# A change to a kernel

A Trainium2 kernel in raw Bass. Each change is traced through the code before it is run; then its result is given, and at the end why.

## The inputs

From the reference program:

~~~python
D_MODEL = 1024
BATCH = 1
SEQ = 256
DEPTH = 2
CHUNK = 64
N_META = 16
D_MIX = D_MODEL
D_POOL = D_MIX // 4
D_CONV = D_MIX // 4
D_RET = D_MIX - D_POOL - D_CONV
POOL_WINDOWS = (2, 4, 8, 16)
N_POOL_GROUPS = len(POOL_WINDOWS)
POOL_GROUP = D_POOL // N_POOL_GROUPS
CONV_WIDTH = 31
RET_HEADS = 4
RET_HEAD_DIM = D_RET // RET_HEADS
ROPE_BASE = 10000.0
D_FF = ((8 * D_MODEL // 3 + 63) // 64) * 64
D_IN = D_POOL + 2 * D_CONV + 4 * D_RET
DEEPNORM_ALPHA = (2.0 * DEPTH) ** 0.25
DEEPNORM_BETA = (8.0 * DEPTH) ** -0.25
LN_EPS = 1e-5
HEAD_DIM = 64
Q_BLOCK = 128
EPS = 1e-6
NEG_INF = -1e30
A_HEADS = 8
A_PATTERNS = ((128, 1), (512, 4), (2048, 16))
B_HEADS = 4
B_DK = 64
B_DV = 128
B_GATE_RANK = 16
B_GATE_TAU = 16.0
B_CHUNK = 64
C_HEADS = 8
C_KV_HEADS = 2
C_WINDOW = 128
D_HEADS = 8
D_Q_RANK = 384
D_KV_RANK = 256
D_NOPE = 64
D_ROPE = 32
D_V = 64
D_FF_2 = -(-8 * D_MODEL // (3 * 256)) * 256
L0_IN = sum(L0_IN_SIZES)
L0_MIX = A_HEADS * HEAD_DIM + B_HEADS * B_DV
def setup_inputs(seed=0):
    out = dict(first_inputs(seed))
    for name, value in second_inputs(seed + 1).items():
        if name != "x":
            out[name + "_2"] = value
    return out
def setup_inputs(seed=0):
    import zlib
    import numpy as np
    out = dict(_drawn_inputs(seed))
    spreads = {}
    factors = {'conv_db': 3.476,
     'conv_ln_b': 6.91,
     'norm_ffn_post_2': 3.329,
     'gla_norm_2': 3.473,
     'mla_q_norm_2': 8.0,
     'mla_kv_norm_2': 7.509}
    for name, (base, spread) in spreads.items():
        noise = np.random.default_rng([zlib.crc32(name.encode()), seed]).standard_normal(out[name].shape)
        drawn = base * np.exp(spread * noise) if base else spread * noise
        out[name] = __import__('jax').numpy.asarray(drawn.astype(out[name].dtype))
    for name, factor in factors.items():
        out[name] = (out[name] * factor).astype(out[name].dtype)
    return out
~~~

## The kernel

This version passes the check below. Parts that the changes do not touch are left out, as marked.

~~~python
from contextlib import ExitStack
import numpy as np
import concourse.bass as bass
from concourse import mybir
F32 = mybir.dt.float32
F32R = mybir.dt.float32r
I32 = mybir.dt.int32
ALU = mybir.AluOpType
ACT = mybir.ActivationFunctionType
AX = mybir.AxisListType
P = 128
D = 1024
KD = D // P
META = 16
SEQ = 256
T = META + SEQ
LAYERS = 2
FT = 22
# ... lines 19 to 21 left out
HEADS = 4
# ... lines 23 to 25 left out
UP_BLOCKS = 2 * KD
# ... lines 27 to 37 left out
BRANCH_FFN, BRANCH_MIX = 0.5 / ALPHA, 1.0 / ALPHA
# ... lines 39 to 41 left out
V_LN, V_PSC, V_CDB, V_CG, V_CB, V_GN, V_DW = 0, 48, 50, 52, 54, 56, 60
NV = V_DW + 2 * TAPS
U_ING, U_INB, U_RMS, U_GATEB, U_GLAN, U_QN, U_KVN = 0, 8, 16, 80, 82, 83, 86
# ... lines 45 to 52 left out
    def next(self, sem, by=1):
        self.skip(sem, by)
        return self.at(sem, 0)
# ... lines 56 to 59 left out
    def value(self, ahead, pairs=0, plus=0):
        return pairs * 2 + (self.c + ahead + plus)
# ... lines 62 to 65 left out
    def wslot(self, ahead):
        return (self.c + ahead + self.flip) % 2
def region(*spans):
    spans = [list(s) for s in spans]
    def take(size):
        size = -(-size // 32) * 32
        for s in spans:
            if s[1] - s[0] >= size:
                s[0] += size
                return s[0] - size
        raise AssertionError((size, spans))
    take.spans = spans
    return take
def pairs_of(eng, n, step, done=2):
# ... lines 80 to 86 left out
def forward(nc, a):
    with ExitStack() as ctx:
# ... lines 89 to 91 left out
        S = SEQ
# ... lines 93 to 111 left out
        g_hi = place("g_hi", [P, FT, T], F32R)
        glo_at = cursor[0]
        g_lo = place("g_lo", [P, FT, T], F32R)
        g_end = cursor[0]
        ones = place("ones", [P, P])
        ident = place("ident", [P, P])
        vec = place("vec", [P, LAYERS, NV])
        uvec = place("uvec", [P, NU])
        sinks = place("sinks", [P, 8])
# ... lines 121 to 146 left out
        one = placer(region((ghi_at + KD * T4, glo_at), (glo_at + KD * T4, g_end), (late_end, limit)))
# ... lines 148 to 172 left out
        table = placer(region((decay_at, rest_at)))
        rel_a = table("rel_a", [P, 2, S])
        logc = table("logc", [P, 2, S])
        rel_c = table("rel_c", [P, 2, S])
        mask_d = table("mask_d", [P, 2, S])
        tril = table("tril", [P, P])
        scan_m = table("scan_m", [P, S])
# ... lines 180 to 185 stand in the diff
        inv_s = table("inv_s", [P, S])
        q2 = table("q2", [P, 2, S])
        tok_s = table("tok_s", [P, 2])
# ... lines 189 to 191 left out
        both = placer(both_at)
        att_s = both("att_s", [P, 2, 2, S + 1])
        att_p = both("att_p", [P, 2, 2, S + 1])
        att_pT = both("att_pT", [P, 2, 4, P])
# ... lines 196 to 199 left out
        odd = placer(region(*both_at.spans))
# ... lines 201 to 220 left out
        qc = odd("qc", [P, 4, S])
        kdup = odd("kdup", [P, 2, S])
        vc = odd("vc", [P, 2, P])
        qd = odd("qd", [P, 8, S])
# ... lines 225 to 230 stand in the diff
            return ctx.enter_context(nc.semaphore(name))
        loaded = [sem(f"raw_loaded{i}") for i in range(2)]
        w_hi_done = sem("w_hi_done")
        w_ready = sem("w_ready")
# ... lines 235 to 237 left out
        chunk_used = sem("chunk_used")
# ... lines 239 to 244 left out
        tables_loaded = sem("tables_loaded")
# ... lines 246 to 311 left out
        mix_ready = sem("mix_ready")
# ... lines 313 to 318 left out
        rt_in = sem("rt_in")
        rt_ready = sem("rt_ready")
# ... lines 321 to 326 stand in the diff
        at_exp = sem("at_exp")
# ... lines 328 to 332 left out
        at_done = sem("at_done")
# ... lines 334 to 351 left out
        c_std = sem("c_std")
# ... lines 353 to 355 left out
        qd_ready = sem("qd_ready")
        qd_copied = sem("qd_copied")
        qd_roped = sem("qd_roped")
        kn_ready = sem("kn_ready")
        kn_copied = sem("kn_copied")
        vd_ready = sem("vd_ready")
        vd_copied = sem("vd_copied")
        kd_ready = sem("kd_ready")
# ... lines 364 to 367 left out
        act_seq = sem("act_seq")
# ... lines 369 to 375 left out
        def half(buf, hd, lo, n):
            return buf[64 * (hd % 2):64 * (hd % 2) + 64, hd // 2, lo:lo + n]
        def both_tiles(row, lo=0):
            return row[:, lo:T].rearrange("p (a n) -> p a n", a=1).broadcast_to([P, 2, T - lo])
        def xk(k):
            return h[:, k, META:T]
        class First:
# ... lines 383 to 388 stand in the diff
            v = u - 1 if u <= start else u - 2
            return v if v >= 0 and unit_banks(v, start)[0] is unit_banks(u, start)[0] else None
# ... lines 391 to 395 left out
        def _(sp):
# ... lines 397 to 400 left out
            sp.dma_start(x_tok[0:META, 2, :], a["x"][2 * P - META:SEQ, :]).then_inc(x_loaded[2], 16)
            sp.dma_start(ident[:], a["ident"]).then_inc(ident_loaded, 16)
            def load(src, blocks, ahead, pairs=0):
                slot = st.slot(ahead)
                sp.wait_ge(w_ready, st.value(ahead, pairs, 1))
                sp.dma_start(raw[:, slot, 0:blocks * P], src).then_inc(loaded[slot], 16)
# ... lines 407 to 443 left out
        def _(pool):
# ... lines 445 to 479 left out
            for l in range(LAYERS):
# ... lines 481 to 489 left out
                residual_sums(2)
# ... lines 491 to 497 stand in the diff
                for u in units:
                    t, b = UNITS[u % UN][0], u % 2
                    pool.wait_ge(at_inv, u + 1)
                    for e in range(2):
                        last = pool.tensor_scalar(att_p[:, b, e, 1:1 + P * (t + 1)],
# ... lines 503 to 514 stand in the diff
        @block.tensor
        def _(pe):
            seen, st, first = Seen(), Stream(), First()
            def mm3(out, w, x, first, last):
                pe.matmul(out, w[0], x[0], start=first, stop=False)
                pe.matmul(out, w[0], x[1], start=False, stop=False)
                return pe.matmul(out, w[1], x[0], start=False, stop=last)
            def wpair(slot, b, n=1):
                return w_hi[:, slot, b * P:(b + n) * P], w_lo[:, slot, b * P:(b + n) * P]
# ... lines 524 to 527 left out
            def chunk_is_split(ahead, pairs=0):
                return st.value(ahead, pairs, 3)
# ... lines 530 to 641 left out
            def ffn(n=T, shifted=0, prelude=False):
                def up(i, j, c=None):
# ... lines 644 to 666 left out
                    last.then_inc(chunk_used, 1)
# ... lines 668 to 672 left out
                    up(i, 1)
# ... lines 674 to 684 stand in the diff
                    lasts[0].then_inc(tile_ready, 1)
                    lasts[1].then_inc(chunk_used, 1)
            def project_out(n=T):
                for c in range(1, OUT_CHUNKS):
                    pe.wait_ge(w_ready, chunk_is_split(c))
                    for e in range(2):
# ... lines 691 to 699 left out
                        last.then_inc(chunk_used if e else tile_ready, 1)
# ... lines 701 to 799 left out
                def scores(hd):
                    for t, (lo, m) in enumerate(KTOK):
                        n = 3 * hd + t
                        if n >= 4:
                            pe.wait_ge(ret_p, seen.at(ret_p, n - 3))
                        pe.matmul(ps[n % 4][0:m, 0:T], kT[:, hd, lo:lo + m], qT[:, hd, :],
                                  start=True, stop=True).then_inc(ret_s, 1)
# ... lines 807 to 855 left out
            def attention(u, units, start, base, q, k, v, ready, v_ready):
# ... lines 857 to 866 left out
                if 0 <= u - 3 < units:
# ... lines 868 to 872 left out
                    if before is not None:
                        pe.wait_ge(at_done, base + before + 1)
# ... lines 875 to 880 left out
                if 0 <= u - 2 < units:
# ... lines 882 to 885 left out
                    if before is not None:
                        pe.wait_ge(at_tc, base + before + 1)
                    for e in range(2):
                        for kt in range(t + 1):
# ... lines 890 to 896 stand in the diff
                          lambda u, hd, t: half(ka, hd, 0, P * (t + 1)),
                          lambda u, hd, kt: va[:, kt, hd * 64:hd * 64 + 64],
                          lambda u: pe.wait_ge(z2_copied, 4 * (u // 2) + 2),
                          lambda u: pe.wait_ge(z2_copied, 4 if u < 4 else 12))
            def between(c):
                if c == 4:
                    pe.wait_ge(z2_copied, 7)
# ... lines 904 to 910 left out
            pe.wait_ge(at_done, UN)
# ... lines 912 to 933 left out
            for hd in range(5):
# ... lines 935 to 946 left out
                if hd:
                    pe.wait_ge(gla_sqd, hd)
                    pe.matmul(ps[hd - 1][:, 0:S], ones[:], g_sq[:, hd - 1, :], start=True, stop=True)\
                        .then_inc(gla_var, 1)
            pe.wait_ge(gla_done, 2)
# ... lines 952 to 982 stand in the diff
                        pe.wait_ge(c_sqd, g + 1)
                        if g:
                            pe.wait_ge(z2_copied, 25 + 6)
                        for k in range(n):
                            last = pe.matmul(ps[4 + g][:, 0:S], ones[:], y[:, k0 + k, 0:S],
# ... lines 988 to 1002 stand in the diff
                                last = mm3(bank[:, t * 2 * P:(t + 1) * 2 * P], hpair(k, t * P, P),
                                           wpair(slot, 2 * k, 2), k == 0, k == KD - 1)
# ... lines 1005 to 1007 left out
                    last.then_inc(chunk_used if e else tile_ready, 1)
# ... lines 1009 to 1012 left out
            pe.wait_ge(z2_copied, 25 + 10)
            def latent(k, lo, n):
                return g_hi[:, k, lo:lo + n], g_lo[:, k, lo:lo + n]
            pe.wait_ge(w_ready, chunk_is_split(0))
            pe.wait_ge(c_ready, 5)
            for j in range(4):
                if j >= 2:
                    pe.wait_ge(kn_copied, j - 1)
# ... lines 1021 to 1053 stand in the diff
                pe.wait_ge(x_ready, k + 1)
                for t in range(2):
                    last = pe.transpose(ps[k][:, t * P:(t + 1) * P], h[:, k, META + t * P:META + (t + 1) * P],
                                        ident[:])
                last.then_inc(out_t, 1)
        @block.scalar
        def _(act):
            seen, st, first = Seen(), Stream(), First()
            def split_next(blocks, pairs=0, ahead=1, spare=False, part=None):
                if blocks:
                    slot, into = st.slot(ahead), w_hi[:, st.wslot(ahead)]
                    if spare:
                        into = wx_hi
                    act.wait_ge(loaded[slot], st.loads(ahead, pairs))
                    if part is not None:
                        act.wait_ge(chunk_used, st.value(ahead, pairs, -1))
                    elif not spare:
                        act.wait_ge(chunk_used, st.value(ahead, pairs))
                    lo = part * blocks // 2 * P if part else 0
                    hi = blocks // 2 * P if part == 0 else blocks * P
                    last = act.activation(into[:, lo:hi], raw[:, slot, lo:hi], ACT.Copy)
                    if part != 0:
                        last.then_inc(w_hi_done, 1)
# ... lines 1077 to 1266 left out
            def mix_split(k, n):
                act.activation(g_hi[:, k, first.lo:n], y[:, k, first.lo:n], ACT.Copy,
                               scale=BRANCH_MIX if n == T else 1.0)\
                    .then_inc(mix_hi, 1)
# ... lines 1271 to 1481 left out
            act.activation(k_tok[:].rearrange("p t j n -> p (t j n)"), ps[7][:, :], ACT.Copy).then_inc(gla_ktc, 1)
            act.wait_ge(at_done, UN)
# ... lines 1484 to 1486 left out
            for hd in range(6):
# ... lines 1488 to 1490 left out
                if 1 <= hd < 5:
                    act.wait_ge(gla_var, hd)
                    act.activation(g_std[:, hd - 1, :], ps[hd - 1][:, 0:S], ACT.Sqrt, scale=1.0 / P,
                                   bias=eps[:, 1:2]).then_inc(gla_std, 1)
                if hd >= 2:
                    act.wait_ge(gla_done, hd - 1)
                    mix_split(4 + hd - 2, S)
            project_out(S)
# ... lines 1499 to 1508 stand in the diff
            for k in range(5):
                last = act.activation(y[:, k, 0:S], cqkv[:, k, :], ACT.Square)
# ... lines 1511 to 1517 stand in the diff
                    last = act.activation(kdup[64 * e:64 * e + 64, kv, :], q2[64 * kv:64 * kv + 64, 1, :], ACT.Copy)
            last.then_inc(kdup_ready, 1)
            split_next(2 * KD, 0, 5)
            for g, width in enumerate((384, 256)):
                act.wait_ge(c_var, g + 1)
# ... lines 1523 to 1529 stand in the diff
                                      scale=tok_s[:, t:t + 1])
            last.then_inc(vc_ready, 1)
            for k in range(5):
# ... lines 1533 to 1585 stand in the diff
            post_norm()
            for k in range(KD):
                act.wait_ge(out_t, k + 1)
                act.activation(x_tok[:, 0:2, k * P:(k + 1) * P],
                               ps[k][:, 0:2 * P].rearrange("p (t n) -> p t n", t=2), ACT.Copy).then_inc(out_c, 1)
        @block.vector
        def _(dve):
            seen, st, first = Seen(), Stream(), First()
            def link(ins):
                ins.then_inc(dve_seq, 1)
                dve.wait_ge(dve_seq, seen.next(dve_seq))
            def split_next(blocks, pairs=0, ahead=1, spare=False):
                if blocks:
                    slot, n = st.slot(ahead), blocks * P
                    hi, lo = (wx_hi, wx_lo) if spare else (w_hi[:, st.wslot(ahead)], w_lo[:, st.wslot(ahead)])
                    dve.wait_ge(w_hi_done, st.value(ahead, pairs, 1))
                    dve.tensor_tensor(lo[:, 0:n], raw[:, slot, 0:n], hi[:, 0:n].bitcast(F32), ALU.subtract)\
                        .then_inc(w_ready, 1)
# ... lines 1604 to 1795 left out
                def take(c):
                    deferred_norm(c, q_ffn[:, c % 2], 2 * (c % 2), ps[2 * c:2 * c + 2], True)
# ... lines 1798 to 1900 left out
            def mix_split(tiles, n):
                lo = first.lo
                for k in tiles:
                    dve.wait_ge(mix_hi, seen.next(mix_hi))
                    dve.scalar_tensor_tensor(g_lo[:, k, lo:n], y[:, k, lo:n], BRANCH_MIX if n == T else 1.0,
                                             g_hi[:, k, lo:n].bitcast(F32), ALU.mult, ALU.subtract)\
                        .then_inc(mix_ready, 1)
# ... lines 1908 to 1936 left out
            for l in range(LAYERS):
# ... lines 1938 to 1953 left out
                def conv_tap(i):
# ... lines 1955 to 1960 left out
                    else:
                        ins = dve.scalar_tensor_tensor(out, u, w, out, ALU.mult, ALU.add)
# ... lines 1963 to 1973 left out
                def take(c):
                    z = 2 * c
                    if c == 2:
                        dve.wait_ge(z_copied, seen.at(z_copied, 2))
                    deferred_norm(c, q_in[:, c % 2], 2 * c, ps[z:z + 2], False)
# ... lines 1979 to 2066 left out
            def logits(u, low, add_bias):
                t, j = UNITS[u % UN]
                b, keys = u % 2, P * (t + 1)
                dve.wait_ge(at_s, u + 1)
                if u >= 2:
                    dve.wait_ge(at_exp, u - 1)
                if low == 0:
                    dve.tensor_copy(att_s[:, b, :, 0], sinks[:, 2 * j:2 * j + 2])
                start = UN if u < UN else 2 * UN
                link(add_bias(unit_banks(u, start), b, t, j, keys))
                dve.tensor_reduce(att_max[:, b, :], att_s[:, b, :, low:1 + keys], AX.X, ALU.max, negate=True)\
                    .then_inc(at_max, 1)
            def inverse(u):
                dve.wait_ge(at_exp, u + 1)
                dve.reciprocal(att_inv[:, u % 2, :], att_sum[:, u % 2, :]).then_inc(at_inv, 1)
            def sloped(rel):
                def add(banks, b, t, j, keys):
                    for e in range(2):
                        last = dve.scalar_tensor_tensor(att_s[:, b, e, 1:1 + keys], rel[:, t, 0:keys],
                                                        2.0 ** -(2 * j + e + 1), banks[e][:, 0:keys],
                                                        ALU.mult, ALU.add)
                    return last
                return add
# ... lines 2090 to 2095 left out
            def causal(banks, b, t, j, keys):
# ... lines 2097 to 2100 left out
            def in_stream(sizes, after, before, then):
                for c in range(len(sizes)):
                    before(c)
                    if c:
# ... lines 2105 to 2111 stand in the diff
                if 2 <= c < UN + 2:
                    logits(c - 2, 1, dilated)
                if 3 <= c < UN + 3:
# ... lines 2115 to 2167 left out
            for i in range(6):
# ... lines 2169 to 2177 left out
                if i >= 2:
                    mix_split((i + 2,), S)
            project_out(S)
            seen.skip(var_ready, 1)
# ... lines 2182 to 2192 stand in the diff
                    dve.wait_ge(chunk_used, st.value(c, 0, 2))
# ... lines 2194 to 2212 stand in the diff
            link(dve.reciprocal(gf[:, :, 0:S], sig[:, :, 0:S]))
            take(4, 0, qc[:, 0, :], scale=dev_s).then_inc(z2_copied, 1)
            for k in range(5):
                g, col = (0, U_QN + k) if k < 3 else (1, U_KVN + k - 3)
                dve.scalar_tensor_tensor(cqkv[:, k, :], cqkv[:, k, :], uvec[:, col:col + 1],
                                         gf[:, g, 0:S], ALU.mult, ALU.mult).then_inc(c_nrm, 1)
            take(4, 1, qc[:, 1, :], scale=dev_s).then_inc(z2_copied, 1)
            for k in range(5):
                dve.wait_ge(c_hi, k + 1)
# ... lines 2222 to 2254 stand in the diff
            post_norm(U_RMS + 56)
def tables():
# ... lines 2257 to 2263 left out
    seen = chunk[:, None] <= chunk[None, :]
# ... lines 2265 to 2270 left out
    ang = (np.arange(T, dtype=np.float32)[:, None] * inv[None, :]).T.astype(f8)
# ... lines 2272 to 2283 left out
    t["rel_c"] = by_tile(np.where((rel >= 0) & (rel <= 127), -rel, -1e30))
    t["mask_d"] = by_tile(np.where(rel >= 0, 0.0, -1e30))
    i = np.arange(P)
    t["tril"] = (i[:, None] <= i[None, :]) & (i[:, None] // 64 == i[None, :] // 64)
    t["scan_m"] = np.tile(np.arange(SEQ) % 64 != 0, (P, 1))
    half = 16
# ... lines 2290 to 2298 stand in the diff
    return w.reshape(k // P, P, n // cols, cols).transpose(2, 1, 0, 3)
# ... lines 2300 to 2318 left out
    return np.stack([g, u], axis=3).reshape(FT, P, UP_BLOCKS * P)
# ... lines 2320 to 2323 left out
def lay_out(i):
# ... lines 2325 to 2339 left out
    a["even_w"] = in_chunks(padded(i["ab_w_in_2"][0], D, 25 * P), EVEN_GROUPS, EVEN_ORDER)
# ... lines 2341 to 2347 stand in the diff
    w = i["mla_w_uq_2"][0].reshape(384, 8, 96)
    w = np.concatenate([w, w[:, :, 80:96], w[:, :, 64:80]], axis=2).reshape(384, 8 * P)
# ... lines 2350 to 2370 left out
        for col, name, n in ((V_PSC, "pool_scale", 2), (V_CDB, "conv_db", 2), (V_CG, "conv_ln_g", 2),
                             (V_CB, "conv_ln_b", 2), (V_GN, "ret_gn_g", 4)):
# ... lines 2373 to 2387 left out
    a["sinks"] = np.tile(i["swa_sinks_2"][0], (P, 1))
# ... lines 2389 to 2405 left out
~~~

## The check

Each version is built for the chip and then run in the instruction-level simulator with its race detector on. The run must end, and the outputs must be finite and agree with the reference within bounds. A version can fail by a data race, a semaphore race, a deadlock, NaN or inf, wrong values, a read of memory that it has not written, or a refusal by the build. The simulator fills memory that was never written with NaN and refuses most reads of bytes that still belong to an earlier tile.

## Change 1, to the kernel above

~~~diff
--- before.py
+++ after.py
@@ -180,6 +180,7 @@
         gup = table("gup", [P, 2, P])
         rcos = table("rcos", [P, S])
         rsin = table("rsin", [P, S])
+        rope_q = table("rope_q", [P, S])
         dev = table("dev", [P, S])
         var_e = table("var_e", [P, S])
         dev_s = table("dev_s", [P, S])
@@ -225,6 +226,13 @@
         kd = odd("kd", [P, 8, S])
         vd = odd("vd", [P, 2, 512])
         rt = odd("rt", [P, 2, S])
+        o_tok = odd("o_tok", [P, 2, 512])
+        o_max = odd("o_max", [P, 4, 8])
+        o_sum = odd("o_sum", [P, 4, 8])
+        o_inv = odd("o_inv", [P, 4, 8])
+        o_sink = odd("o_sink", [P, 2, 8])
+        n_sinks = odd("n_sinks", [P, 8])
+        c_max = odd("c_max", [P, 8, 2])
         cqkv = place("cqkv", [P, 5, S], offset=sq_at)
         ps = [ctx.enter_context(nc.psum_tensor(f"bank{i}", [P, 512], F32)) for i in range(8)]
         def sem(name):
@@ -321,6 +329,18 @@
         kq_ready = sem("kq_ready")
         kdup_ready = sem("kdup_ready")
         vc_ready = sem("vc_ready")
+        od_s = sem("od_s")
+        od_max = sem("od_max")
+        od_exp = sem("od_exp")
+        od_t = sem("od_t")
+        od_tc = sem("od_tc")
+        od_o = sem("od_o")
+        od_norm = sem("od_norm")
+        od_tt = sem("od_tt")
+        od_hi = sem("od_hi")
+        od_lo = sem("od_lo")
+        sink_in = sem("sink_in")
+        sink_exp = sem("sink_exp")
         z2_copied = sem("z2_copied")
         at_s = sem("at_s")
         at_max = sem("at_max")
@@ -383,6 +403,7 @@
             lo = 0
         UNITS = [(t, j) for j in range(4) for t in range(2)]
         UN = len(UNITS)
+        ODD_UNITS = [(p, t, j) for p in range(2) for t in range(2) for j in range(4)]
         def unit_banks(u, start):
             return ps[0:4] if u >= start and u % 2 else ps[4:8]
         def same_banks(u, start):
@@ -491,7 +512,7 @@
                 if l == LAYERS - 1:
                     for dst, name in ((rel_a, "rel_a"), (logc, "logc"), (rel_c, "rel_c"), (mask_d, "mask_d"),
                                       (tril, "tril"), (scan_m, "scan_m"), (gup, "gup"), (rcos, "rcos"),
-                                      (rsin, "rsin")):
+                                      (rsin, "rsin"), (rope_q, "rope_q")):
                         pool.dma_start(dst[:], a[name]).then_inc(tables_loaded, 16)
                 residual_sums(1)
             def divide(units):
@@ -503,12 +524,12 @@
                                                   att_p[:, b, e, 1:1 + P * (t + 1)],
                                                   att_inv[:, b, e:e + 1], None, ALU.mult)
                     last.then_inc(at_norm, 1)
-            for units in (range(UN), range(UN, 3 * UN)):
-                if units[0]:
+            for layer in range(2):
+                if layer:
                     add_tiles(squared, sq, S, KD)
                 else:
                     seen.skip(squared, KD)
-                divide(units)
+                    divide(range(UN))
                 add_tiles(squared, sq, S)
                 add_tiles(squared, sq, S, KD)
                 add_tiles(squared, sq, S)
@@ -674,11 +695,12 @@
                 st.c += FT
                 seen.skip(up_free, FT)
                 ffn_down(n)
-            def project_first(tiles, n=T):
+            def project_first(tiles, n=T, ready=mix_ready):
                 if 0 in tiles:
                     pe.wait_ge(w_ready, chunk_is_split(0))
                 for k in tiles:
-                    pe.wait_ge(mix_ready, seen.next(mix_ready))
+                    if ready is not None:
+                        pe.wait_ge(ready, seen.next(ready))
                     lasts = [mm3(ps[4 + e][:, first.lo:n], wpair(st.wslot(0), e * KD + k), gpair(k, n),
                                  k == 0, k == KD - 1) for e in range(2)]
                 if KD - 1 in tiles:
@@ -890,7 +912,7 @@
                             last = pe.transpose(unit_banks(u, start)[2][:, (2 * e + kt) * P:(2 * e + kt + 1) * P],
                                                 att_p[:, u % 2, e, 1 + kt * P:1 + (kt + 1) * P], ident[:])
                     last.then_inc(at_t, 1)
-            pe.wait_ge(tables_loaded, 16 * 9)
+            pe.wait_ge(tables_loaded, 16 * 10)
             squares_sum(S)
             def step_a(u):
                 attention(u, UN, UN, 0, lambda u, hd, t: half(qa, hd, t * P, P),
@@ -952,31 +974,76 @@
             project_first(range(KD), S)
             project_out(S)
             ffn_s()
-            def step_cd(u):
-                def ready(u):
-                    if u < UN:
-                        pe.wait_ge(z2_copied, 25 + 6 + u // 2 + 1)
-                        pe.wait_ge(kdup_ready, 1)
-                        if u == 0:
-                            pe.wait_ge(c_std, 2)
+            def scores(u):
+                p, t, j = ODD_UNITS[u]
+                if p == 0:
+                    pe.wait_ge(z2_copied, 25 + 6 + j + 1)
+                    pe.wait_ge(kdup_ready, 1)
+                    if u == 0:
+                        pe.wait_ge(c_std, 2)
+                else:
+                    pe.wait_ge(qd_roped, 2 * j + 2)
+                    pe.wait_ge(kd_ready, 1)
+                    pe.wait_ge(kn_copied, 4)
+                if u >= 2:
+                    pe.wait_ge(od_max if u < 10 else od_exp, u - 1)
+                for e in range(2):
+                    hd, out = 2 * j + e, ps[4 + u % 2][:, e * S:e * S + P * (t + 1)]
+                    if p == 0:
+                        last = pe.matmul(out, half(qc, hd, t * P, P),
+                                         kdup[64 * e:64 * e + 64, hd // 4, 0:P * (t + 1)], start=True, stop=True)
                     else:
-                        pe.wait_ge(qd_roped, 2 * (u % UN // 2) + 2)
-                        pe.wait_ge(kd_ready, 1)
-                attention(u, 2 * UN, UN, UN,
-                          lambda u, hd, t: half(qc, hd, t * P, P) if u < UN else qd[0:96, hd, t * P:(t + 1) * P],
-                          lambda u, hd, t: kdup[64 * (hd % 2):64 * (hd % 2) + 64, hd // 4, 0:P * (t + 1)]
-                          if u < UN else kd[0:96, hd, 0:P * (t + 1)],
-                          lambda u, hd, kt: vc[:, kt, (hd // 4) * 64:(hd // 4) * 64 + 64]
-                          if u < UN else vd[:, kt, hd * 64:hd * 64 + 64], ready,
-                          lambda u: pe.wait_ge(vc_ready, 1))
+                        pe.matmul(out, qd[:, hd, t * P:(t + 1) * P], kd[:, hd, 0:P * (t + 1)],
+                                  start=True, stop=False)
+                        last = pe.matmul(ps[4 + u % 2][:, e * S + t * P:e * S + (t + 1) * P], ident[:],
+                                         mask_d[:, t, t * P:(t + 1) * P], start=False, stop=True)
+                last.then_inc(od_s, 1)
+            def transposes(u):
+                t = ODD_UNITS[u][1]
+                pe.wait_ge(od_exp, u + 1)
+                if u >= 2:
+                    pe.wait_ge(od_tc, u - 1)
+                for e in range(2):
+                    for kt in range(t + 1):
+                        o = (e * (t + 1) + kt) * P
+                        last = pe.transpose(ps[6 + u % 2][:, o:o + P], att_p[:, u % 2, e, kt * P:(kt + 1) * P], ident[:])
+                last.then_inc(od_t, 1)
+            def weighted(u):
+                p, t, j = ODD_UNITS[u]
+                pe.wait_ge(od_tc, u + 1)
+                if p == 0:
+                    pe.wait_ge(vc_ready, 1)
+                    pe.wait_ge(z2_copied, 25 + 8)
+                else:
+                    pe.wait_ge(vd_copied, 2)
+                    pe.wait_ge(od_lo, t + 1)
+                for e in range(2):
+                    hd = 2 * j + e
+                    for kt in range(t + 1):
+                        v = vd[:, kt, hd * 64:hd * 64 + 64] if p else vc[:, kt, (hd // 4) * 64:(hd // 4) * 64 + 64]
+                        last = pe.matmul(ps[2 + t][:, hd * 64:hd * 64 + 64], att_pT[:, u % 2, e * (t + 1) + kt, :], v,
+                                         start=kt == 0, stop=kt == t)
+                last.then_inc(od_o, 1)
+            def by_feature(p, t):
+                pe.wait_ge(od_norm, 2 * p + t + 1)
+                for k in range(4):
+                    last = pe.transpose(ps[2 + t][:, k * P:(k + 1) * P], o_tok[:, t, k * P:(k + 1) * P], ident[:])
+                last.then_inc(od_tt, 1)
+            def step(u):
+                if u < 16:
+                    scores(u)
+                if 0 <= u - 2 < 16:
+                    transposes(u - 2)
+                if 0 <= u - 3 < 16:
+                    weighted(u - 3)
             def between(c):
                 if c == 2:
                     pe.wait_ge(sum_in, seen.next(sum_in))
                 elif c == 3:
                     pe.wait_ge(inv_ready, 2)
-                    pe.wait_ge(z2_copied, 25 + 4)
+                    pe.wait_ge(z2_copied, 25 + 2)
                     for t in range(2):
-                        last = pe.matmul(ps[3][:, t:t + 1], inv_s[:, t * P:(t + 1) * P], ones[:, 0:1],
+                        last = pe.matmul(ps[1][:, t:t + 1], inv_s[:, t * P:(t + 1) * P], ones[:, 0:1],
                                          start=True, stop=True)
                     last.then_inc(tok_mm, 1)
                     for g, (k0, n) in enumerate(((0, 3), (3, 2))):
@@ -988,15 +1055,17 @@
                                              start=k == 0, stop=k == n - 1)
                         last.then_inc(c_var, 1)
                 if c >= 4:
-                    step_cd(c - 4)
+                    step(c - 4)
             first_pair()
             for c in range(2, len(ODD_GROUPS)):
                 pe.wait_ge(w_ready, chunk_is_split(c))
                 for e in range(2):
                     z = 2 * c + e
                     if z >= 8:
-                        pe.wait_ge(z2_copied, 25 + (3, 1, 2, 7)[z - 8])
-                    bank, slot = ps[z if z < 8 else z % 3], st.wslot(c)
+                        pe.wait_ge(z2_copied, 25 + (3, 4, 1, 2)[z - 8])
+                    if z == 11:
+                        pe.wait_ge(vc_ready, 1)
+                    bank, slot = ps[z if z < 8 else (2, 3, 0, 1)[z - 8]], st.wslot(c)
                     if ODD_ORDER[z] in ODD_TOKEN:
                         for t in range(2):
                             for k in range(KD):
@@ -1021,33 +1090,41 @@
                 for k in range(2):
                     last = mm3(ps[j % 2][:, 0:S], wpair(st.wslot(0), 8 * k + j), latent(3 + k, 0, S), k == 0, k == 1)
                 last.then_inc(kn_ready, 1)
-            step_cd(2)
+                if j % 2:
+                    step(2 + j // 2)
             for t in range(2):
+                pe.wait_ge(kn_copied, 3 + t)
                 for k in range(2):
-                    last = mm3(ps[2 + t][:, 0:512], latent(3 + k, t * P, P), wpair(st.wslot(0), 8 * k + 4, 4),
+                    last = mm3(ps[t][:, 0:512], latent(3 + k, t * P, P), wpair(st.wslot(0), 8 * k + 4, 4),
                                k == 0, k == 1)
                 last.then_inc(chunk_used if t else vd_ready, 1)
-            step_cd(3)
-            pe.wait_ge(kn_copied, 4)
-            pe.wait_ge(vd_copied, 2)
-            for c in range(2):
-                pe.wait_ge(w_ready, chunk_is_split(1 + c))
-                for e in range(4):
-                    z = 4 * c + e
-                    if z >= 4:
-                        pe.wait_ge(qd_copied, z - 3)
-                    for k in range(3):
-                        last = mm3(ps[z % 4][:, 0:S], wpair(st.wslot(1 + c), 3 * e + k), latent(k, 0, S),
-                                   k == 0, k == 2)
-                    last.then_inc(chunk_used if e == 3 else qd_ready, 1)
-                    if e % 2:
-                        step_cd(4 + z // 2)
+                step(4 + t)
+            for z in range(8):
+                c, e = z // 4, z % 4
+                if e == 0:
+                    pe.wait_ge(w_ready, chunk_is_split(1 + c))
+                if z < 2:
+                    pe.wait_ge(vd_copied, z + 1)
+                else:
+                    pe.wait_ge(qd_roped, z - 1)
+                for k in range(3):
+                    last = mm3(ps[z % 2][:, 0:S], wpair(st.wslot(1 + c), 3 * e + k), latent(k, 0, S), k == 0, k == 2)
+                last.then_inc(chunk_used if e == 3 else qd_ready, 1)
+                if z % 2:
+                    step(6 + z // 2)
+                if z == 5:
+                    by_feature(0, 0)
             st.c += 3
-            pe.wait_ge(qd_copied, 8)
-            for u in range(UN, 2 * UN + 3):
-                step_cd(u)
-            pe.wait_ge(at_done, 3 * UN)
-            project_first(range(KD), S)
+            for u in range(10, 19):
+                step(u)
+                if u == 11:
+                    by_feature(0, 1)
+                if u == 16:
+                    by_feature(1, 0)
+            project_first(range(4), S, None)
+            by_feature(1, 1)
+            pe.wait_ge(od_lo, 4)
+            project_first(range(4, KD), S, None)
             project_out(S)
             ffn_s()
             for k in range(KD):
@@ -1499,10 +1576,25 @@
             new_residual(U_RMS + 16, False, UP_BLOCKS)
             ffn_s(UP_BLOCKS)
             new_residual(U_RMS + 32, True, UP_BLOCKS)
-            SCALE_D = 96 ** -0.5
             seen.skip(z2_copied, 25)
-            def step_cd(u):
-                attention(u, 2 * UN, UN, UN, lambda u: 0 if u < UN else 1, lambda u: 0 if u < UN else 4)
+            def weights(u):
+                p, t, j = ODD_UNITS[u]
+                act.wait_ge(od_max, u + 1)
+                if u >= 2:
+                    act.wait_ge(od_t, u - 1)
+                for e in range(2):
+                    src = ps[4 + u % 2][:, e * S:e * S + P * (t + 1)] if p else att_s[:, u % 2, e, 0:P * (t + 1)]
+                    col = slice(2 * j + e, 2 * j + e + 1)
+                    last = act.activation(att_p[:, u % 2, e, 0:P * (t + 1)], src, ACT.Exp,
+                                          bias=o_max[:, 2 * p + t, col], accum_out=o_sum[:, 2 * p + t, col])
+                last.then_inc(od_exp, 1)
+            def sink_weights(t):
+                act.wait_ge(sink_in, t + 1)
+                act.activation(o_sink[:, t, :], o_sink[:, t, :], ACT.Exp).then_inc(sink_exp, 1)
+            def high_part(p, t):
+                act.wait_ge(od_tt, 2 * p + t + 1)
+                act.activation(g_hi[:, 4 * p:4 * p + 4, t * P:(t + 1) * P],
+                               ps[2 + t][:, :].rearrange("p (k n) -> p k n", n=P), ACT.Copy).then_inc(od_hi, 1)
             split_next(2 * KD, 0, 3)
             split_next(2 * KD, 0, 4)
             act.wait_ge(z2_copied, 25 + 5)
@@ -1511,7 +1603,7 @@
                 if k in (2, 4):
                     last.then_inc(c_sqd, 1)
             act.wait_ge(rt_in, 1)
-            act.activation(rt[64:96, 1, :], q2[96:128, 0, :], ACT.Copy).then_inc(rt_ready, 1)
+            act.activation(rt[64:128, 1, :], q2[0:64, 0, :], ACT.Copy).then_inc(rt_ready, 1)
             act.wait_ge(kq_ready, 1)
             for kv in range(2):
                 for e in range(2):
@@ -1523,7 +1615,7 @@
                 act.activation(sig[:, g, 0:S], ps[4 + g][:, 0:S], ACT.Sqrt, scale=1.0 / width,
                                bias=eps[:, 1:2]).then_inc(c_std, 1)
             act.wait_ge(tok_mm, 1)
-            act.activation(tok_s[:], ps[3][:, 0:2], ACT.Copy, scale=1.0 / P).then_inc(act_seq, 1)
+            act.activation(tok_s[:], ps[1][:, 0:2], ACT.Copy, scale=1.0 / P).then_inc(act_seq, 1)
             act.wait_ge(act_seq, 3)
             for t in range(2):
                 last = act.activation(vc[:, t, :], ps[7][:, (2 * t + 1) * P:(2 * t + 2) * P], ACT.Copy,
@@ -1533,53 +1625,44 @@
                 act.wait_ge(c_nrm, k + 1)
                 act.activation(g_hi[:, k, 0:S], cqkv[:, k, :], ACT.Copy).then_inc(c_hi, 1)
             split_next(16, 0, 6)
-            step_cd(0)
+            weights(0)
             seen.skip(tile_ready, 4)
             st.c += len(ODD_GROUPS)
             split_next(12, 0, 1)
-            step_cd(1)
+            weights(1)
             for j in range(4):
                 act.wait_ge(kn_ready, j + 1)
                 act.activation(kd[0:64, 2 * j, :], ps[j % 2][0:64, 0:S], ACT.Copy)
                 act.activation(kd[0:64, 2 * j + 1, :], ps[j % 2][64:128, 0:S], ACT.Copy).then_inc(kn_copied, 1)
-            step_cd(2)
+                if j % 2:
+                    weights(2 + j // 2)
             for t in range(2):
                 if t:
                     act.wait_ge(chunk_used, st.value(0, 0, 2))
                 else:
                     act.wait_ge(vd_ready, 1)
-                act.activation(vd[:, t, :], ps[2 + t][:, :], ACT.Copy).then_inc(vd_copied, 1)
+                act.activation(vd[:, t, :], ps[t][:, :], ACT.Copy).then_inc(vd_copied, 1)
+                if t == 0:
+                    weights(4)
             split_next(12, 0, 2)
-            step_cd(3)
-            for c in range(2):
-                if c:
-                    split_next(2 * KD, 0, 3)
-                    step_cd(5)
-                for e in range(4):
-                    z = 4 * c + e
-                    if e == 3:
-                        act.wait_ge(chunk_used, st.value(1 + c, 0, 2))
-                    else:
-                        act.wait_ge(qd_ready, 3 * c + e + 1)
-                    if z < 2:
-                        act.wait_ge(kd_ready, 1)
-                    else:
-                        act.wait_ge(qd_roped, z - 1)
-                    act.activation(qd[0:96, z, :], ps[z % 4][0:96, 0:S], ACT.Copy, scale=SCALE_D)
-                    act.activation(rt[64:96, z % 2, :], ps[z % 4][96:128, 0:S], ACT.Copy, scale=SCALE_D)\
-                        .then_inc(qd_copied, 1)
-                    if e == 1:
-                        step_cd(4 + 2 * c)
+            weights(5)
+            sink_weights(0)
+            weights(6)
+            split_next(2 * KD, 0, 3)
+            weights(7)
+            weights(8)
+            weights(9)
+            high_part(0, 0)
+            sink_weights(1)
+            weights(10)
+            weights(11)
+            high_part(0, 1)
+            split_next(2 * KD, 0, 4)
             st.c += 3
-            for u in range(UN - 1, 2 * UN + 3):
-                step_cd(u)
-                if UN + 4 <= u < UN + 8:
-                    act.wait_ge(at_done, 2 * UN)
-                    mix_split(u - UN - 4, S)
-            act.wait_ge(at_done, 3 * UN)
-            for k in range(4, KD):
-                mix_split(k, S)
-            split_next(2 * KD, 0, 1)
+            for u in range(12, 16):
+                weights(u)
+            high_part(1, 0)
+            high_part(1, 1)
             project_out(S)
             new_residual(U_RMS + 48, False, UP_BLOCKS)
             ffn_s(0)
@@ -2105,7 +2188,7 @@
                         split_next(sizes[c + 1] * KD if c + 1 < len(sizes) else after, 0, c + 1)
                     then(c)
                 st.c += len(sizes)
-            dve.wait_ge(tables_loaded, 16 * 9)
+            dve.wait_ge(tables_loaded, 16 * 10)
             dve.wait_ge(x0_ready, KD)
             pre_norm(U_RMS)
             def before(c):
@@ -2182,11 +2265,51 @@
             new_residual(U_RMS + 8, False, UP_BLOCKS)
             ffn_s(UP_BLOCKS)
             new_residual(U_RMS + 24, True, UP_BLOCKS)
-            def step_cd(u):
-                if u < 2 * UN:
-                    logits(UN + u, 0 if u < UN else 1, sloped(rel_c) if u < UN else causal)
-                if u >= 1:
-                    inverse(UN + u - 1)
+            def largest(u):
+                p, t, j = ODD_UNITS[u]
+                b, keys, out = u % 2, P * (t + 1), o_max[:, 2 * p + t, 2 * j:2 * j + 2]
+                bank = ps[4 + b]
+                dve.wait_ge(od_s, u + 1)
+                if p:
+                    dve.tensor_reduce(out, bank[:, :].rearrange("p (e n) -> p e n", e=2)[:, :, 0:keys], AX.X, ALU.max,
+                                      negate=True).then_inc(od_max, 1)
+                    return
+                if u >= 2:
+                    dve.wait_ge(od_exp, u - 1)
+                for e in range(2):
+                    last = dve.scalar_tensor_tensor(att_s[:, b, e, 0:keys], rel_c[:, t, 0:keys], 2.0 ** -(2 * j + e + 1),
+                                                    bank[:, e * S:e * S + keys], ALU.mult, ALU.add)
+                link(last)
+                link(dve.tensor_reduce(c_max[:, u, :], att_s[:, b, :, 0:keys], AX.X, ALU.max, negate=True))
+                dve.tensor_tensor(out, c_max[:, u, :], n_sinks[:, 2 * j:2 * j + 2], ALU.min).then_inc(od_max, 1)
+            def copied(u):
+                t = ODD_UNITS[u][1]
+                dve.wait_ge(od_t, u + 1)
+                if u >= 2:
+                    dve.wait_ge(od_o, u - 1)
+                n = 2 * (t + 1)
+                dve.tensor_copy(att_pT[:, u % 2, 0:n, :].rearrange("p a n -> p (a n)"), ps[6 + u % 2][:, 0:n * P])\
+                    .then_inc(od_tc, 1)
+            def sink_terms(t):
+                dve.tensor_tensor(o_sink[:, t, :], o_max[:, t, :], sinks[:], ALU.add).then_inc(sink_in, 1)
+            def by_sums(p, t):
+                i = 2 * p + t
+                dve.wait_ge(od_exp, 4 * i + 4)
+                if p == 0:
+                    dve.wait_ge(sink_exp, t + 1)
+                    link(dve.tensor_tensor(o_sum[:, i, :], o_sum[:, i, :], o_sink[:, t, :], ALU.add))
+                link(dve.reciprocal(o_inv[:, i, :], o_sum[:, i, :]))
+                dve.wait_ge(od_o, 4 * i + 4)
+                dve.tensor_tensor(o_tok[:, t, :].rearrange("p (a n) -> p a n", n=64),
+                                  ps[2 + t][:, :].rearrange("p (a n) -> p a n", n=64),
+                                  o_inv[:, i, :].rearrange("p (a n) -> p a n", n=1).broadcast_to([P, 8, 64]),
+                                  ALU.mult).then_inc(od_norm, 1)
+            def low_part(p, t):
+                dve.wait_ge(od_hi, 2 * p + t + 1)
+                hi = g_hi[:, 4 * p:4 * p + 4, t * P:(t + 1) * P]
+                dve.tensor_tensor(g_lo[:, 4 * p:4 * p + 4, t * P:(t + 1) * P],
+                                  ps[2 + t][:, :].rearrange("p (k n) -> p k n", n=P), hi.bitcast(F32),
+                                  ALU.subtract).then_inc(od_lo, 1)
             link(dve.tensor_scalar(dev_s[:], inv_s[:], 64 ** -0.5, None, ALU.mult))
             def take(c, e, dst, rows=slice(0, P), scale=inv_s):
                 if e or c < 2:
@@ -2194,19 +2317,21 @@
                 else:
                     dve.wait_ge(tile_ready, seen.next(tile_ready))
                 z = 2 * c + e
-                return dve.tensor_tensor(dst, ps[z if z < 8 else z % 3][rows, 0:S], scale[rows, :], ALU.mult)
+                bank = ps[z if z < 8 else (2, 3, 0, 1)[z - 8]]
+                return dve.tensor_tensor(dst, bank[rows, 0:S], scale[rows, :], ALU.mult)
             for z in range(5):
                 take(z // 2, z % 2, cqkv[:, z, :]).then_inc(z2_copied, 1)
-            take(2, 1, rt[64:96, 0, :], slice(64, 96))
-            take(2, 1, q2[96:128, 0, :], slice(96, 128)).then_inc(rt_in, 1)
+            take(2, 1, rt[64:128, 0, :], slice(64, 128))
+            take(2, 1, q2[0:64, 0, :], slice(0, 64)).then_inc(rt_in, 1)
             dve.wait_ge(rt_in, 1)
-            dve.tensor_tensor(rt[64:96, 0, :], rt[64:96, 0, :], rcos[64:96, :], ALU.mult).then_inc(z2_copied, 1)
+            dve.tensor_tensor(rt[64:128, 0, :], rt[64:128, 0, :], rcos[64:128, :], ALU.mult).then_inc(z2_copied, 1)
+            dve.tensor_scalar(n_sinks[:], sinks[:], -1.0, None, ALU.mult)
             split_next(2 * KD, 0, 4)
             take(3, 0, q2[:, 1, :]).then_inc(kq_ready, 1)
             dve.wait_ge(rt_ready, 1)
-            link(dve.tensor_tensor(rt[64:96, 1, :], rt[64:96, 1, :], rsin[64:96, :], ALU.mult))
+            link(dve.tensor_tensor(rt[64:128, 1, :], rt[64:128, 1, :], rsin[64:128, :], ALU.mult))
             for hd in range(8):
-                last = dve.tensor_tensor(kd[64:96, hd, :], rt[64:96, 0, :], rt[64:96, 1, :], ALU.add)
+                last = dve.tensor_tensor(kd[64:128, hd, :], rt[64:128, 0, :], rt[64:128, 1, :], ALU.add)
             last.then_inc(kd_ready, 1)
             split_next(2 * KD, 0, 5)
             dve.wait_ge(c_std, 2)
@@ -2222,33 +2347,62 @@
                 dve.tensor_tensor(g_lo[:, k, 0:S], cqkv[:, k, :], g_hi[:, k, 0:S].bitcast(F32),
                                   ALU.subtract).then_inc(c_ready, 1)
             split_next(16, 0, 6)
-            step_cd(0)
+            largest(0)
             for e in range(2):
                 take(5, e, qc[:, 2 + e, :], scale=dev_s).then_inc(z2_copied, 1)
             st.c += len(ODD_GROUPS)
-            step_cd(1)
+            def rotated(z):
+                if z % 4 == 3:
+                    dve.wait_ge(chunk_used, st.value(1 + z // 4, 0, 2))
+                else:
+                    dve.wait_ge(qd_ready, 3 * (z // 4) + z % 4 + 1)
+                dve.tensor_tensor(qd[:, z, :], ps[z % 2][:, 0:S], rope_q[:], ALU.mult).then_inc(qd_roped, 1)
             split_next(12, 0, 1)
-            step_cd(2)
+            largest(1)
+            for u in range(2, 5):
+                largest(u)
+                copied(u - 2)
+            sink_terms(0)
             split_next(12, 0, 2)
-            step_cd(3)
-            for z in range(8):
-                if z == 4:
-                    split_next(2 * KD, 0, 3)
-                    step_cd(5)
-                dve.wait_ge(qd_copied, z + 1)
-                dve.tensor_tensor(qd[64:96, z, :], qd[64:96, z, :], rcos[64:96, :], ALU.mult)
-                link(dve.tensor_tensor(rt[64:96, z % 2, :], rt[64:96, z % 2, :], rsin[64:96, :], ALU.mult))
-                dve.tensor_tensor(qd[64:96, z, :], qd[64:96, z, :], rt[64:96, z % 2, :], ALU.add)\
-                    .then_inc(qd_roped, 1)
-                if z in (1, 5):
-                    step_cd(4 + z // 2)
+            largest(5)
+            copied(3)
+            rotated(0)
+            rotated(1)
+            largest(6)
+            copied(4)
+            rotated(2)
+            rotated(3)
+            split_next(2 * KD, 0, 3)
+            by_sums(0, 0)
+            largest(7)
+            copied(5)
+            rotated(4)
+            rotated(5)
+            largest(8)
+            copied(6)
+            rotated(6)
+            rotated(7)
+            largest(9)
+            copied(7)
+            sink_terms(1)
+            low_part(0, 0)
+            largest(10)
+            copied(8)
+            by_sums(0, 1)
+            largest(11)
+            copied(9)
+            low_part(0, 1)
+            split_next(2 * KD, 0, 4)
             st.c += 3
-            for u in range(UN - 1, 2 * UN + 1):
-                step_cd(u)
-                if UN + 4 <= u < UN + 8:
-                    mix_split((u - UN - 4,), S)
-            mix_split(range(4, KD), S)
-            split_next(2 * KD, 0, 1)
+            for u in range(12, 18):
+                if u < 16:
+                    largest(u)
+                copied(u - 2)
+                if u == 14:
+                    by_sums(1, 0)
+            low_part(1, 0)
+            by_sums(1, 1)
+            low_part(1, 1)
             project_out(S, None, True)
             new_residual(U_RMS + 40, False, UP_BLOCKS)
             ffn_s(0)
@@ -2290,9 +2444,13 @@
     freqs = (10000.0 ** (-np.arange(half, dtype=np.float32) / np.float32(half))).astype(np.float32)
     ang = (np.arange(SEQ, dtype=np.float32)[:, None] * freqs[None, :]).T.astype(f8)
     c, s = np.zeros((P, SEQ)), np.zeros((P, SEQ))
-    c[64:96] = np.concatenate([np.cos(ang), np.cos(ang)])
-    s[64:96] = np.concatenate([-np.sin(ang), np.sin(ang)])
+    cos, sin = np.concatenate([np.cos(ang), np.cos(ang)]), np.concatenate([-np.sin(ang), np.sin(ang)])
+    c[64:96], c[96:128] = cos, sin
+    s[64:96], s[96:128] = sin, cos
     t["rcos"], t["rsin"] = c, s
+    q = np.ones((P, SEQ))
+    q[64:96], q[96:128] = cos, sin
+    t["rope_q"] = q * 96 ** -0.5
     return {k: np.ascontiguousarray(v, dtype=np.float32) for k, v in t.items()}
 def blocks(w, cols=P):
     k, n = w.shape
@@ -2341,7 +2499,9 @@
     w = i["cd_w_in_2"][0]
     odd = np.zeros((D, 12 * P), np.float32)
     odd[:, :1408] = w[:, :1408]
-    odd[:, 1408 + 64:1408 + 96] = w[:, 1408:1440]
+    odd[:, 1408 + 32:1408 + 64] = odd[:, 1408 + 64:1408 + 96] = w[:, 1408:1440]
+    odd[:, 1408:1408 + 16] = w[:, 1424:1440]
+    odd[:, 1408 + 16:1408 + 32] = w[:, 1408:1424]
     odd[:, 1408 + 96:1408 + 112] = w[:, 1424:1440]
     odd[:, 1408 + 112:1408 + 128] = w[:, 1408:1424]
     a["odd_w"] = in_chunks(odd, ODD_GROUPS, ODD_ORDER)
~~~

### Trace

1. The hunks in order.
   - Tables: `rope_q` joins the table region.
   - Odd region: `o_tok`, `o_max`, `o_sum`, `o_inv`, `o_sink`, `n_sinks` and `c_max`.
   - Twelve semaphores (`od_*`, `sink_in`, `sink_exp`), and `ODD_UNITS` of 16.
   - Pool: a tenth table DMA; `divide` runs only for layer 0.
   - PE: `project_first` gets `ready`; `tables_loaded` becomes 160; `step_cd` becomes `scores`, `transposes`, `weighted` and `by_feature`. Units 8..11 of the projection use banks 2, 3, 0, 1; the token sums go to `ps[1]`; kn, vd and q use banks 0 and 1.
   - ACT: `weights`, `sink_weights`, `high_part`; rope copies widen to 64 rows; a split moves earlier.
   - DVE: `largest`, `copied`, `sink_terms`, `by_sums`, `low_part`, `rotated`.
   - Host: rope tables and the columns of `odd_w`.

2. Is there space? The table region gains 1 KiB. The odd region gains 4096 bytes for `o_tok` and under 1 KiB for the rest. The spans and lines 201 to 220 are left out, so the total cannot be formed.

3. Rope arithmetic. Projection block 11 gives rows 0:32 swapped k, 32:64 k, 64:96 k, 96:128 swapped k. `rt[64:128,0]` times `rcos` is (k·cos, swap·sin). `rt[64:128,1]`, from rows 0:64, times `rsin` is (swap·sin, k·cos). Their sum is rotated k in both 64:96 and 96:128. `rotated` gives (q·cos, swap·sin) times 96^-0.5. The 128-row dot product is therefore rotated q · rotated k plus the nope part. All of `kd` (0:64 by ACT, 64:128 by DVE) and `qd` is written. `scores` waits for `kd_ready`, `kn_copied` 4 and `qd_roped` 2j+2.

4. Projection banks. z=8 takes bank 2 after count 25+3 (z=2 read), z=9 bank 3 after 25+4, z=10 bank 0 after 25+1, z=11 bank 1 after 25+2. The token sums in `ps[1]` start after 25+2. ACT reads them before `vc_ready`, for which z=11 waits. `kn` in banks 0 and 1 follows 25+10; vd waits for `kn_copied` 3 and 4; q waits for `vd_copied`, then `qd_roped` z-1. Each reuse is ordered.

5. First steps. `scores(0)` uses bank 4 after `c_std` 2 and z2 count 25+7. `scores(2)` reuses it after `od_max` 1; in the first half only DVE reads the score bank. `scores(10)` waits for `od_exp` 9, and the Exp read is itself behind `od_max`. `transposes(0)` uses bank 6, freed through `kdup_ready`; `transposes(1)` uses bank 7, freed by `vc_ready`. `weighted(0)` uses bank 2 after 25+8.

6. Deadlock, early. Step 3 on PE needs `od_exp` 2 and `od_tc` 1. DVE `copied(0)` follows `largest(2)`, met by `scores(2)` in step 2. ACT `weights(3)` needs `od_max` 4 and `od_t` 2, both reachable within step 3. Step 6 needs `od_tc` 4; `copied(3)` needs `od_t` 4 (step 5) and `od_o` 2 (step 4). `rotated(0)` and `rotated(1)` need z=0 and z=1, issued before step 6. The ring moves.

7. Middle. `by_sums(0,0)` needs `od_exp` 4, `sink_exp` 1 and `od_o` 4 (step 6). Step 8 then `by_feature(0,0)` needs `od_norm` 1, given before `largest(7)`. `copied(7)` needs `od_t` 8 and `od_o` 6. `weighted(8)` in step 11 needs `od_lo` 1, given before `largest(10)`. `largest(10)` needs `scores(10)` in step 10, which waits for `od_exp` 9 and `qd_roped` 6. This holds too.

8. Last. `by_sums(1,0)` at u=14 needs `od_o` 12 from step 14, whose `od_tc` 12 came from u=13. `by_feature(1,0)` follows step 16. `copied(15)` needs `od_t` 16 from step 17; `by_sums(1,1)` needs `od_o` 16 from step 18. PE then reaches `by_feature(1,1)` and waits for `od_lo` 4. No cycle appears.

9. Does `high_part(0,0)` overwrite latents in `g_hi[:,0:4,0:P]` that q blocks 6 and 7 still need? `by_feature(0,0)` is issued before those blocks, so `od_tt` alone would not order it. However ACT runs `weights(9)` first, which needs `od_max` 10, hence `od_s` 10 from `scores(9)`, issued after z=7. The Trainium skill has matmuls complete in program order, so the latents have been read.

10. `project_first(range(4), S, None)` has no wait of its own on tiles 0..3. `weighted(12)` already took `od_lo` 2, covering both halves of tiles 0..3. Banks 4 and 5 are free because `transposes(15)` took `od_exp` 16. Tiles 4..7 follow `od_lo` 4.

11. Same-engine reads on DVE. `sink_terms(0)` reads unit 3's `o_max` after the links in `largest(4)`. `sink_terms(1)` reads unit 7's after `copied(7)`, whose `od_t` 8 descends from `od_max` 8. `by_sums` links its chain. `n_sinks` has links between write and use; the wait that covers loading `sinks` is not printed.

12. Accumulation. With p=1, `start=True` covers 128(t+1) columns and the mask matmul adds on the diagonal block with the bits set. For t=1, no `stop` matmul writes columns 0:128; the Trainium skill (PSUM page) gives `last_mm` no observable effect on hardware. Later starts clear bits and not data, and each earlier group in the bank is finished, so the 64-column groups of `weighted` also survive.

13. Values. With p=0, `o_max` is minus the maximum with the sink included. `o_sink` becomes exp(sink − max) and joins the sum. The normalised `o_tok` block k holds heads 2k and 2k+1, transposed into tile 4p+k. This matches.

14. Splits. The split with ahead 4 needs the second q chunk used (z=7), which precedes it. ahead 4 before `st.c += 3` equals the former ahead 1 after it.

15. Row tiles. With p=0, e=0 uses rows 0:64 and e=1 rows 64:128, both writing `ps[4 + u % 2]` at columns 0 and 256. The Trainium skill (PSUM page) says different row tiles may not write one bank at the same time and reports a collision when they do. The old code gave each head its own bank. No wait stands between the two, so on the chip this is a real hazard. Whether the check's detector models overlap between two PE instructions issued in order is not shown.

16. Forecast. Every cross-engine handover and count closes. The riskiest new access is `high_part(0,0)` over the latents, closed by `act.wait_ge(od_max, u + 1)` in `weights(9)`. What remains open is the row-tile pair in one bank, then region space. A pass is the more likely result; a PSUM conflict is the first failure to expect otherwise.

Verdict before the run: it passes the check (chance of passing: 64 in 100).

### Result

The version failed with a data race.

~~~text
PsumBankConflict: PSUM bank conflict (core 0): PE WRITE(bank4) and the earlier PE WRITE(bank4) both use PSUM bank 4, partitions 0-31, and nothing orders them: the earlier instruction is PE instruction #10836 and engine PE is only synchronized with PE instructions through #10811. PSUM collision: two Tensor Engine matmuls from different row tiles (stationary operands at SBUF partitions 0 and 64, tiling mode 64x128) write the same PSUM bank quadrant (partitions 0-127 and 0-127) without ordering. The PE array runs different row tiles of one tiling mode concurrently; on trn2 this is NRT error 1004 (PSUM_COLLISION) at 4 or more fp32 columns per matmul and silently wrong sums at 1-2 columns.
Prior Instruction I-7833 :  PE Matmult wait:S[c_std]>=2 out=[dt.float32@bank4_set:[[512, 128], [1, 128]]] in=[dt.float32@kdup_152_set:[[512, 64], [1, 128]], dt.float32@qc_151_set:[[1024, 64], [1, 128]]] start_tensor_calc=True stop_tensor_calc=True tile_size=(64, 128) tile_position=(0, 0) 
Current Instruction I-7834 :  PE Matmult out=[dt.float32@bank4_set+256:[[512, 128], [1, 128]]] in=[dt.float32@kdup_152_set+32768:[[512, 64], [1, 128]], dt.float32@qc_151_set+65536:[[1024, 64], [1, 128]]] start_tensor_calc=True stop_tensor_calc=True tile_size=(64, 128) tile_position=(64, 0)  update:S[od_s]++1
~~~

## Why change 1 failed

Another version passed the same check. Against the failing version (the hunks that bear on the fault; 7 others are left out):

~~~diff
--- before.py
+++ after.py
@@ -403,7 +403,8 @@
             lo = 0
         UNITS = [(t, j) for j in range(4) for t in range(2)]
         UN = len(UNITS)
-        ODD_UNITS = [(p, t, j) for p in range(2) for t in range(2) for j in range(4)]
+        ODD_UNITS = [(p, t, slice(h, h + 3 - p, 2 - p)) for p in range(2) for t in range(2)
+                     for h in ((0, 2, 4, 6) if p else (0, 1, 4, 5))]
         def unit_banks(u, start):
             return ps[0:4] if u >= start and u % 2 else ps[4:8]
         def same_banks(u, start):
@@ -975,23 +976,23 @@
             project_out(S)
             ffn_s()
             def scores(u):
-                p, t, j = ODD_UNITS[u]
+                p, t, heads = ODD_UNITS[u]
                 if p == 0:
-                    pe.wait_ge(z2_copied, 25 + 6 + j + 1)
+                    pe.wait_ge(z2_copied, 25 + 6 + (heads.start + 2) // 2 + 1)
                     pe.wait_ge(kdup_ready, 1)
                     if u == 0:
                         pe.wait_ge(c_std, 2)
                 else:
-                    pe.wait_ge(qd_roped, 2 * j + 2)
+                    pe.wait_ge(qd_roped, heads.start + 2)
                     pe.wait_ge(kd_ready, 1)
                     pe.wait_ge(kn_copied, 4)
                 if u >= 2:
                     pe.wait_ge(od_max if u < 10 else od_exp, u - 1)
-                for e in range(2):
-                    hd, out = 2 * j + e, ps[4 + u % 2][:, e * S:e * S + P * (t + 1)]
+                for e, hd in enumerate(range(8)[heads]):
+                    out = ps[4 + u % 2][:, e * S:e * S + P * (t + 1)]
                     if p == 0:
                         last = pe.matmul(out, half(qc, hd, t * P, P),
-                                         kdup[64 * e:64 * e + 64, hd // 4, 0:P * (t + 1)], start=True, stop=True)
+                                         kdup[64 * (hd % 2):64 * (hd % 2) + 64, hd // 4, 0:P * (t + 1)], start=True, stop=True)
                     else:
                         pe.matmul(out, qd[:, hd, t * P:(t + 1) * P], kd[:, hd, 0:P * (t + 1)],
                                   start=True, stop=False)
~~~

In the first half (`p == 0`) `scores` gives a unit heads `hd = 2 * j + e`. Both operands of the matmul follow the head's parity: `half(qc, hd, t * P, P)` starts at partition 0 for an even head and 64 for an odd one, and `kdup[64 * e:64 * e + 64, ...]` does the same. Both outputs go to one bank, `ps[4 + u % 2][:, e * S:...]`. For unit 0 these are I-7833, tile position (0, 0), columns 0:128 of bank 4, and I-7834, tile position (64, 0), columns 256:384. Nothing stands between them, and queue order does not keep two row tiles apart.

In the passing kernel, `sloped` reads `banks[e]`, so each head of a pair had its own bank.

The repair cures this. The new `ODD_UNITS` pairs heads (0,2), (1,3), (4,6), (5,7), and `kdup` is sliced by `hd % 2`, so one unit stays in one row tile. Odd heads fall on odd `u` and so on bank 5. The z2 wait follows the new heads, and in the second half the `qd_roped` wait keeps its values; the lines for columns, slopes and sinks are not printed.

A chip would be harmed: the PSUM page, like the message, gives error 1004 for two row tiles writing one bank and quadrant at 4 or more fp32 columns; here there are 128 or 256. The rule comes from both.

The trace in hindsight. Step 15 reached the exact pair, banks and columns, and quoted the governing rule. It then set the finding aside with "Whether the check's detector models overlap between two PE instructions issued in order is not shown". Step 16 accordingly ranked it as merely open and forecast a pass. What was assumed is that a fault certain from the code might escape the check. The check is stated to run a race detector, and the PSUM page makes this collision an error that issue order does not prevent. The printed lines suffice: with `p == 0`, every unit has one even and one odd head, one bank `ps[4 + u % 2]`, and no wait inside `for e in range(2)`. It therefore occurs in unit 0, on every schedule, before any later risk. Step 15 also saw that the earlier code used a bank per head, which marks the shared bank as what the change introduced. A recount of the other steps (the `od_*` counts, bank reuse, latents, rope) turned up no false number.

To carry over. When a change packs the outputs of several matmuls with 64-row operands into one PSUM bank, check that back-to-back writers of that bank start at the same SBUF partition. If they differ, in one tiling mode and on the same bank quadrant, with no wait or explicit drain between, count it as a failure, since disjoint columns and PE issue order do not help.
